# A change to a kernel

A Trainium2 kernel in raw Bass. Each change is traced through the code before it is run; then its result is given, and at the end why.

## The inputs

From the reference program:

~~~python
D_MODEL = 2048
BATCH = 1
SEQ = 512
DEPTH = 1
N_META = 16
MIX_WIDTH = D_MODEL
RWKV_WIDTH = MIX_WIDTH // 2
RWKV_HEAD_DIM = 64
RWKV_HEADS = RWKV_WIDTH // RWKV_HEAD_DIM
RWKV_LORA_W = 64
RWKV_LORA_A = 64
RWKV_SHIFT_COLS = 3 * RWKV_WIDTH + RWKV_LORA_W + RWKV_LORA_A
RWKV_COLS = RWKV_SHIFT_COLS + RWKV_WIDTH
DIFF_WIDTH = MIX_WIDTH - RWKV_WIDTH
DIFF_HEAD_DIM = 64
DIFF_V_DIM = 2 * DIFF_HEAD_DIM
DIFF_HEADS = DIFF_WIDTH // DIFF_V_DIM
DIFF_COLS = 4 * DIFF_WIDTH
IN_COLS = RWKV_COLS + DIFF_COLS
ROPE_THETA = 10000.0
Q_BLOCK = 128
NORM_EPS = 1e-6
GN_EPS = 64e-5
SUBLN_EPS = 1e-5
kernel_name = "hymba_rwkv7_diffattn_hybrid"
_drawn_inputs = setup_inputs
def setup_inputs(seed: int = 0) -> dict:
    key = jax.random.key(seed)
    ks = jax.random.split(key, 24)
    f32 = jnp.float32
    nrm = lambda k, shape, s: jax.random.normal(k, shape, f32) * s
    H, Dh = RWKV_HEADS, RWKV_HEAD_DIM
    return {
        "x": nrm(ks[0], (BATCH, SEQ, D_MODEL), 1.0),
        "meta_tokens": nrm(ks[1], (N_META, D_MODEL), 1.0),
        "pre_norm_w": 1.0 + nrm(ks[2], (DEPTH, D_MODEL), 0.05),
        "w_in": nrm(ks[3], (DEPTH, D_MODEL, IN_COLS), D_MODEL ** -0.5),
        "rwkv_mu": jax.random.uniform(ks[4], (DEPTH, RWKV_SHIFT_COLS), f32, 0.0, 1.0),
        "rwkv_w0": jax.random.uniform(ks[5], (DEPTH, RWKV_WIDTH), f32, -3.0, 1.0),
        "rwkv_w_up": nrm(ks[6], (DEPTH, RWKV_LORA_W, RWKV_WIDTH), 0.1),
        "rwkv_a0": nrm(ks[7], (DEPTH, RWKV_WIDTH), 0.1),
        "rwkv_a_up": nrm(ks[8], (DEPTH, RWKV_LORA_A, RWKV_WIDTH), 0.1),
        "rwkv_k_k": 0.85 + nrm(ks[9], (DEPTH, RWKV_WIDTH), 0.05),
        "rwkv_k_a": 1.0 + nrm(ks[10], (DEPTH, RWKV_WIDTH), 0.05),
        "rwkv_r_k": nrm(ks[11], (DEPTH, H, Dh), 0.1),
        "rwkv_gn_w": 1.0 + nrm(ks[12], (DEPTH, RWKV_WIDTH), 0.05),
        "rwkv_gn_b": nrm(ks[13], (DEPTH, RWKV_WIDTH), 0.01),
        "diff_lam_q1": nrm(ks[14], (DEPTH, DIFF_HEAD_DIM), 0.1),
        "diff_lam_k1": nrm(ks[15], (DEPTH, DIFF_HEAD_DIM), 0.1),
        "diff_lam_q2": nrm(ks[16], (DEPTH, DIFF_HEAD_DIM), 0.1),
        "diff_lam_k2": nrm(ks[17], (DEPTH, DIFF_HEAD_DIM), 0.1),
        "diff_subln_w": 1.0 + nrm(ks[18], (DEPTH, DIFF_V_DIM), 0.05),
        "w_out": nrm(ks[19], (DEPTH, MIX_WIDTH, D_MODEL), MIX_WIDTH ** -0.5),
        "post_norm_w": 1.0 + nrm(ks[20], (DEPTH, D_MODEL), 0.05),
    }
def setup_inputs(seed=0):
    import zlib
    import numpy as np
    out = dict(_drawn_inputs(seed))
    spreads = {}
    factors = {'rwkv_k_k': 200.0,
     'rwkv_gn_b': 35.274,
     'diff_lam_q1': 200.0,
     'diff_subln_w': 9.322,
     'rwkv_a0': 4.271,
     'rwkv_k_a': 3.654,
     'rwkv_gn_w': 3.952,
     'diff_lam_q2': 3.097}
    for name, (base, spread) in spreads.items():
        noise = np.random.default_rng([zlib.crc32(name.encode()), seed]).standard_normal(out[name].shape)
        drawn = base * np.exp(spread * noise) if base else spread * noise
        out[name] = __import__('jax').numpy.asarray(drawn.astype(out[name].dtype))
    for name, factor in factors.items():
        out[name] = (out[name] * factor).astype(out[name].dtype)
    return out
~~~

## The kernel

This version passes the check below. Parts that the changes do not touch are left out, as marked.

~~~python
import math
import numpy as np
import concourse.bass as bass
from concourse import mybir
from contextlib import ExitStack
F32 = mybir.dt.float32
F32R = mybir.dt.float32r
F16 = mybir.dt.float16
ALU = mybir.AluOpType
ACT = mybir.ActivationFunctionType
AX = mybir.AxisListType.X
P = 128
D = 2048
SEQ = 512
META = 16
L = SEQ + META
KT = D // P
RW = 1024
NP_ = RW // P
HD = 64
CH = 64
PAD = CH - META
TP = PAD + L
NC = TP // CH
TG = 5
TPX = TG * P
GC = 3
NG = NC // GC
SC = NC - 1
# ... lines 30 to 45 left out
EPS, GN_EPS, SUB_EPS = 1e-6, 64e-5, 1e-5
# ... lines 47 to 49 left out
PC = {}
# ... lines 51 to 53 left out
    PC[_name] = _n
    _n += _rows
N_PAR = _n
NORM_ORDER = (4, 0, 1, 2, 3)
def constants():
# ... lines 59 to 61 left out
    ident = (s == t).astype(np.float32)
    col = np.arange(CH)[None, :]
    masks = np.concatenate([s % CH < col, s % CH <= col], 1).astype(np.float32)
    centre = ident - same / CH
    block = same.astype(np.float32)
    heads = np.stack([(i < HD), (i >= HD)], 1).astype(np.float32)
# ... lines 68 to 92 left out
def hybrid_layer(nc, x, meta_tokens, pre_norm_w, w_in, rwkv_mu, rwkv_w0, rwkv_w_up, rwkv_a0, rwkv_a_up,
# ... lines 94 to 96 left out
    with ctx:
        def sb(name, shape, dt=F32):
            return ctx.enter_context(nc.sbuf_tensor(name, shape, dt))
        def sem(name):
            return ctx.enter_context(nc.semaphore(name))
# ... lines 102 to 109 left out
        par = sb("par", [P, N_PAR])
        om_mu = sb("om_mu", [P, 25])
        half_w0 = sb("half_w0", [P, 8])
        half_a0 = sb("half_a0", [P, 8])
        half_ka = sb("half_ka", [P, 8])
        om_ka = sb("om_ka", [P, 8])
# ... lines 116 to 118 left out
        lora = sb("lora", [P, TPX])
        xk = sb("xk", [P, TP])
        xv = sb("xv", [P, TP])
        xr = sb("xr", [P, TP])
# ... lines 123 to 125 left out
        t512b = tanh_g[:]
        ARENA = 16192
        arena = sb("arena", [P, ARENA])
        taken = {}
        def carve(stage, name, n, dt=F32):
            at = taken.get(stage, 0)
            words = n if dt is F32 else n // 2
            taken[stage] = at + words
            assert taken[stage] <= ARENA, (stage, name, taken[stage])
            v = arena[:, at:at + words]
            return v if dt is F32 else v.bitcast(dt)
        ysum = carve("rwkv", "ysum", SEQ)
        t512 = carve("rwkv", "t512", SEQ)
        gn_small = carve("rwkv", "gn_small", 8)
        gn_pow = carve("rwkv", "gn_pow", 8)
        wu = au = carve("rwkv", "wu_au", P)
        ew = carve("rwkv", "ew", NC * (CH + 1))
        ew3 = ew.rearrange("p (c t) -> p c t", c=NC)
        w_ends = [carve("rwkv", f"w_end{b}", NC) for b in range(2)]
        kk_small = carve("rwkv", "kk_small", 2 * TG)
        kk_pow = carve("rwkv", "kk_pow", 2 * TG)
        rkp = carve("rwkv", "rkp", TPX)
        tmp = carve("rwkv", "tmp", TPX)
        ar = carve("rwkv", "ar", NC * 2 * P)
        ar3 = ar.rearrange("p (c t) -> p c t", c=NC)
        ar5 = ar.rearrange("p (c k h t) -> p c k h t", c=NC, k=2, h=2)
        bk = carve("rwkv", "bk", NC * P).rearrange("p (c t) -> p c t", c=NC)
# ... lines 153 to 160 left out
        state0 = carve("rwkv", "state0", HD)
        g_sb = carve("rwkv", "g_sb", P)
        top, bottom = slice(0, HD), slice(HD, P)
        halves = (top, bottom)
# ... lines 165 to 173 stand in the diff
        x16 = carve("rwkv", "x16", GC * P, F16)
        xt16 = carve("rwkv", "xt16", GC * P, F16)
        z16 = carve("rwkv", "z16", GC * P, F16)
        r16 = z16
        taken["start"] = 3 * SEQ + TPX
# ... lines 179 to 214 left out
        def c32v(name):
            at, w = C32[name]
            return c32[:, at:at + w]
        def c16v(k):
            return c16[:, k * P:(k + 1) * P]
        ident, ident16 = c32v("ident"), c16v(0)
# ... lines 221 to 223 left out
        tiles = [ctx.enter_context(nc.psum_tensor(f"tile{b}", [P, 1024], F32)) for b in range(2)]
        ma = ctx.enter_context(nc.psum_tensor("ma", [P, 1024], F32))
        mb = ctx.enter_context(nc.psum_tensor("mb", [P, 1024], F32))
        S = {}
        def s(name):
            if name not in S:
                S[name] = sem(name)
# ... lines 231 to 249 stand in the diff
        def inv_at(g, step):
            return INV_AT + INV_SPAN * g + INV_SPAN * step / INV_STEPS
        def level_at(g, l, step):
            return inv_at(g, LEVEL_AT + LEVEL_STEP * (l - 1) + step)
# ... lines 254 to 257 left out
        def chunk_home(i, ch, late=0):
            return ch + GC * ((i - late) % 2) if ch >= NC - GC else ch
        def w_end_of(i, late=0):
            return w_ends[(i - late) % 2]
        def groups_so_far(i, g, late=0):
            return i * NG + (g + 1 - NG * (1 + late))
        def chunks_so_far(i, ch, late=0):
            return (i - 1 - late) * NC + ch + 1
        def states_so_far(i, ch, late=0):
            return (i - 1 - late) * SC + ch + 1
        def kept_so_far(i, ch, late=0):
# ... lines 269 to 285 stand in the diff
            return 12 if gn else 0
        def attn_at(gn, qi):
            return 20.5 + 12.2 * qi if gn else 6.5 + 13.0 * qi
        def mixed(i):
            return ymix[:, i, :]
        def column(table, at, i):
            return table[:, at + i:at + i + 1]
# ... lines 293 to 338 left out
        def _(sp):
# ... lines 340 to 362 left out
            def body(i, proj, work, gn):
                if proj is None:
                    return
                first = 0 if proj == "rwkv" else NP_
# ... lines 367 to 412 left out
        def _(pe):
            mm = nc.tensor.matmul
# ... lines 415 to 432 left out
            for k in range(KT + LORA_LAG):
# ... lines 434 to 443 left out
                if k >= LORA_LAG:
# ... lines 445 to 447 left out
                    last = feature_tile(tiles[0], h, h, c, True)
                    if c == UK - 1:
                        last.then_inc(s("unit_used"), 1)
# ... lines 451 to 517 stand in the diff
                        last = mm(ma[:, h * 512 + c * P:h * 512 + (c + 1) * P].rearrange("p (k t) -> p k t", k=2),
                                  bk[rows, cs[c], :], ar5[rows, cs[c], :, h, :], start=True, stop=True)
                last.then_inc(s("ab_done"), 1)
                yield inv_at(g, TURN_AT)
# ... lines 522 to 526 left out
                for l in range(1, LEVELS):
# ... lines 528 to 539 left out
                    if l == 1:
# ... lines 541 to 543 left out
                        last.then_inc(s("bk_turned"), 1)
# ... lines 545 to 575 left out
            def chain_pe(i, g, late, work, gn):
                b = g % 2
                n = groups_so_far(i, g, late)
                for c in range(GC):
                    ch = g * GC + c
                    m = chunks_so_far(i, ch, late)
                    home = suv[:, chunk_home(i, ch, late), :]
                    yield chain_at(g, 3 * c, late, work)
# ... lines 584 to 596 stand in the diff
                            pe.wait_ge(s("y_taken"), n - 1)
                    o = mb[:, 0:P]
                    yo = mb[:, 512 + c * P:512 + (c + 1) * P]
                    mm(o, ar3[:, ch, 0:P], home, start=True, stop=True).then_inc(s("g_done"), 1)
                    if ch > 0:
                        mm(yo, home, ar3[:, ch, P:2 * P], start=True, stop=False)
                    yield chain_at(g, 3 * c + 1, late, work)
                    pe.wait_ge(s("g_taken"), m)
                    mm(o, t_t[b][:, c * P:(c + 1) * P], g_sb, start=True, stop=True).then_inc(s("u_done"), 1)
# ... lines 606 to 611 left out
                    if ch > 0:
                        last = mm(yo, home, b_in3[g][:, c, P:2 * P], start=False, stop=True)
                        if c == GC - 1:
                            last.then_inc(s("y_done"), 1)
            def attn_stage_pe(i, gn):
# ... lines 617 to 619 left out
                if gn:
                    pe.wait_ge(s("inv_taken"), NP_ * NG)
                else:
                    pe.wait_ge(s("o_made"), n - 1)
                pe.wait_ge(s("tile_freed"), i * 4)
# ... lines 625 to 672 left out
            def out_feature(n, k, gens=()):
# ... lines 674 to 677 left out
                for t in range(4):
                    y = slice(t * P, (t + 1) * P)
                    mm(banks[t], hn_hi[:, k, y], w_hi[:, k % RING, :], start=(k == 0), stop=False)
                    mm(banks[t], hn_hi[:, k, y], w_lo[:, k % RING, :], start=False, stop=False)
                    last = mm(banks[t], hn_lo[:, k, y], w_hi[:, k % RING, :], start=False, stop=(k == KT - 1))
                    if t == 3:
                        last.then_inc(s("unit_used"), 1)
                    elif k == KT - 1:
# ... lines 686 to 696 stand in the diff
                    pe.wait_ge(s("tile_freed"), N_TILES)
                    for k in range(KT - 1):
                        out_feature(0, k, gens)
# ... lines 700 to 702 left out
                for k in range(16):
                    q, h = divmod(k, UPT)
                    if proj is not None:
                        u = unit_of(i, k)
# ... lines 707 to 714 stand in the diff
                            last = feature_tile(tiles[(q + 1) % 2], h, h, c, FULL[proj][q],
                                                gens if work == "rwkv" else (), k * UK + c)
# ... lines 717 to 738 left out
        def _(act):
            A = nc.scalar.activation
            steps = Steps(act, "act_step")
# ... lines 742 to 754 left out
            for k in range(KT):
                act.wait_ge(s("x_turned"), k + 1)
                o = (ma, mb)[k % 2]
                A(hn_hi[:, k, :], o[:, TURN:TURN + L], ACT.Copy,
                  scale=par[:, PC["pre"] + k:PC["pre"] + k + 1]).then_inc(s("hn_hi_made"), 1)
# ... lines 760 to 771 left out
            act.wait_ge(s("tile_freed"), 1)
# ... lines 773 to 779 left out
            def tile_act(i, proj, work, gn):
                if proj == "rwkv":
                    for q, (xt, mu) in enumerate(((xk, 8), (xv, 16), (xr, 0))):
                        yield 16 * q + 15.5
                        act.wait_ge(s("unit_used"), i * 16 + (8 + 4 * q))
                        if work == "rwkv" and q == 1:
                            act.wait_ge(s("bonus_taken"), i)
                            act.wait_ge(s("v_turned"), i * NV)
                        elif work == "rwkv":
                            act.wait_ge(s("pads_made"), (i - 1) * NG + 1 if q == 0 else i * NG)
                        A(xt[:, PAD:TP], tiles[(q + 1) % 2][:, EDGE:EDGE + L], ACT.Copy,
                          scale=column(om_mu, mu, i)).then_inc(s("x_based"), 1)
                elif work == "attn":
                    for f in range(2):
                        yield 20.8 if gn and f == 0 else 16 * f + 16.3
                        act.wait_ge(s("tile_freed"), i * 4 + (f + 2))
# ... lines 796 to 799 left out
                A(tanh_g[:], tiles[0][:, 0:SEQ], ACT.Tanh, scale=0.5).then_inc(s("gate_tanh"), 1)
            def sq_act(i, work):
                yield SQ_AT
                act.wait_ge(s("tile_freed"), i * 4 + 2)
                if work == "rwkv":
                    act.wait_ge(s("bonus_taken"), i)
                act.wait_ge(s("zeroed"), 1)
                A(rkp[:, 0:TP], xk[:], ACT.Square, scale=column(par, PC["k_k"], i)).then_inc(s("sq_made"), 1)
            def gn_act(i, work):
                n = i - 1
# ... lines 810 to 853 stand in the diff
                b = g % 2
                n = groups_so_far(i, g)
                W = GC * P
                yield inv_at(g, 0.5)
                act.wait_ge(s("ab_done"), n)
                for h, rows in enumerate(halves):
# ... lines 860 to 865 left out
                A(x16, ma[:, 0:W], ACT.Copy).then_inc(s("t0_taken"), 1)
                for l in range(1, LEVELS):
                    vg = v_turn(g, l)
                    if l == 1:
                        yield level_at(g, l, 0.5)
                        act.wait_ge(s("bk_turned"), n)
                        if i > 1:
                            act.wait_ge(s("s_done"), states_so_far(i - 1, min((g + 1) * GC, SC) - 1))
                        w = min(GC, SC - g * GC) * P
                        A(bk_tok[g][:, 0:w], ma[:, 512:512 + w], ACT.Copy).then_inc(s("bk_taken"), 1)
                    elif vg is not None:
                        yield level_at(g, l, 0.5)
                        act.wait_ge(s("v_turned"), (i - 1) * NV + vg + 1)
                        if i > 1:
                            act.wait_ge(s("y_done"), (i - 1) * NG - 1)
                        n_pairs = len(V_PAIRS[vg])
                        m3 = ma[:, 512:512 + n_pairs * P].rearrange("p (c t) -> p c t", c=n_pairs)
                        for h in range(2 - n_pairs, 2):
                            homes = [chunk_home(i, ch + h) for ch in V_PAIRS[vg]]
                            cs = slice(homes[0], homes[-1] + 1, homes[-1] - homes[0] or 1)
# ... lines 886 to 894 left out
            def chain_act(i, g, late, work, gn):
# ... lines 896 to 920 left out
            def attn_act(i, gn):
# ... lines 922 to 926 left out
                        act.wait_ge(s("tile_freed"), i * 4 - 1)
# ... lines 928 to 938 left out
                act.wait_ge(s("tile_freed"), i * 4 + 1)
                A(gate2[:], gate[:], ACT.Copy).then_inc(s("gate_moved"), 1)
                for qi in range(4):
# ... lines 942 to 945 left out
                    for m, o in ((0, ma), (1, mb)):
                        yield base + 3 + m
                        act.wait_ge(s("neg_made"), c * 2 + (m - 1))
                        A(prob[m][:, 0:width], o[:, at:at + width], ACT.Exp, scale=HD ** -0.5,
                          bias=at_neg[:, m:m + 1], accum_out=at_sum[:, m:m + 1]).then_inc(s("exp_made"), 1)
# ... lines 951 to 954 left out
                    A(attn_t[0:META, 512:512 + P], ma[0:META, 512:512 + P], ACT.Copy).then_inc(s("at_taken"), 1)
                    yield base + 11.5
                    act.wait_ge(s("o_taken"), c)
                    A(o_sq, o_sb[:, qi * P:(qi + 1) * P], ACT.Square,
                      accum_out=at_var[:, qi:qi + 1]).then_inc(s("o_squared"), 1)
            def split_y_act():
                act.wait_ge(s("unit_used"), UPT * N_TILES)
                for k in range(KT):
                    yield max(4 * k - 7, -1) if k < KT - 1 else 200
# ... lines 964 to 974 stand in the diff
                    gens.append(split_y_act())
                gens = begin(*gens)
# ... lines 977 to 992 left out
        def _(pool):
# ... lines 994 to 1006 left out
                split_lo(u, u % RING)
            def powed(done, out_, in_, w, name, n):
# ... lines 1009 to 1015 stand in the diff
                powed("var_taken", gn_pow, gn_small, 8, "gn_powed", i - 1)
            def attn_pool(i, gn):
                yield attn_at(gn, 3) + 12.7
                powed("ovar_taken", at_pow, at_var, 4, "o_powed", i - NP_)
            def body(i, proj, work, gn):
# ... lines 1021 to 1038 left out
        def _(dve):
            V = nc.vector
            steps = Steps(dve, "dve_step")
            TT, STT, TS = V.tensor_tensor, V.scalar_tensor_tensor, V.tensor_scalar
# ... lines 1043 to 1093 left out
            for n in range(2):
                steps(TT(lam_p, lam_in[:, 2 * n * HD:(2 * n + 1) * HD], lam_in[:, (2 * n + 1) * HD:(2 * n + 2) * HD],
                         ALU.mult))
                V.reduce_sum(lam_s[:, n:n + 1], lam_p, AX).then_inc(s("lam_dots"), 1)
                dve.wait_ge(s("lam_dots"), n + 1)
            dve.wait_ge(s("lam_exp"), 1)
            steps(TT(lam[:], lam_s[:, 2:3], lam_s[:, 3:4], ALU.subtract))
            steps(TS(lam[:], lam[:], LAM0, None, ALU.add))
            for v in (xk, xv, xr, lora):
                V.memset(v[:, 0:PAD], 0.0)
            V.memset(lora[:, TP:TPX], 0.0)
            for v in b_in:
# ... lines 1106 to 1111 stand in the diff
                lora[:, PAD + 1:TP], ALU.mult, ALU.add).then_inc(s("tile_freed"), 1)
            def tile_dve(i, proj, work, gn):
                for q in range(3):
                    yield 20 if q == 0 and gn and work == "attn" else 16 * q + 15.6
                    o = tiles[(q + 1) % 2]
                    xt = (xk, xv, xr)[q]
                    if proj == "rwkv":
                        dve.wait_ge(s("x_based"), i * 3 + (q + 1))
                        STT(xt[:, PAD + 1:TP], o[:, EDGE:EDGE + L - 1], column(par, (8, 16, 0)[q], i),
                            xt[:, PAD + 1:TP], ALU.mult, ALU.add).then_inc(s("tile_freed"), 1)
                    else:
                        dve.wait_ge(s("unit_used"), i * 16 + (8 + 4 * q))
                        if work == "rwkv" and q == 1:
                            dve.wait_ge(s("bonus_taken"), NP_)
                            dve.wait_ge(s("v_turned"), NP_ * NV)
                        elif work == "rwkv":
                            dve.wait_ge(s("pads_made"), (NP_ - 1) * NG + 1 if q == 0 else NP_ * NG)
# ... lines 1129 to 1134 left out
                        n, at = (L, EDGE) if full else (SEQ, 0)
                        V.tensor_copy(xt[:, 0:n], o[:, at:at + n]).then_inc(s("tile_freed"), 1)
                yield 63.6
                dve.wait_ge(s("gate_tanh"), i + 1)
                STT(gate[:], tanh_g[:], 1.0, tiles[0][:, 0:SEQ], ALU.add, ALU.mult).then_inc(s("tile_freed"), 1)
            def gn_dve(i, work):
# ... lines 1141 to 1150 stand in the diff
                dve.wait_ge(s("gn_scaled"), n)
                steps(STT(t512, t512, column(par, PC["gn_b"], i - 2), dst, ALU.add, ALU.add))
# ... lines 1153 to 1221 stand in the diff
            def inv_dve(i, g):
                b = g % 2
                n = groups_so_far(i, g)
# ... lines 1225 to 1233 left out
                for h, rows in enumerate(halves):
                    ins = masked(b_in5[g][rows, :, :, h, :], rows, h)
                ins.then_inc(s("ab_taken"), 1)
# ... lines 1237 to 1245 left out
                cs = slice(g * GC, (g + 1) * GC)
# ... lines 1247 to 1269 left out
                V.tensor_copy(t_t[b], ma[:, 512:512 + W]).then_inc(s("inv_taken"), 1)
            def chain_dve(i, g, late, work, gn):
                for c in range(GC):
# ... lines 1273 to 1283 left out
                    if ch < SC:
# ... lines 1285 to 1288 left out
                        for rows in halves:
                            dst = suv[rows, chunk_home(i, ch + 1, late), rows]
                            src, w = mb[rows, rows], w_end_of(i, late)[rows, ch:ch + 1]
                            if ch:
                                ins = STT(dst, src, w, state0[rows, :], ALU.mult, ALU.add)
                            else:
                                ins = TS(dst, src, w, None, ALU.mult)
# ... lines 1296 to 1299 left out
                dve.wait_ge(s("tile_freed"), (n + NP_) * 4 + f - 2)
# ... lines 1301 to 1309 left out
            def attn_dve(i, gn):
# ... lines 1311 to 1327 left out
                for qi in range(4):
# ... lines 1329 to 1349 left out
                    V.tensor_copy(o_sb[:, qi * P:(qi + 1) * P], mb[:, 0:P]).then_inc(s("o_taken"), 1)
# ... lines 1351 to 1353 left out
                TS(at_var, at_var, 1.0 / P, SUB_EPS, ALU.mult, ALU.add).then_inc(s("ovar_taken"), 1)
# ... lines 1355 to 1357 left out
                TT(o3, o3, at_pow.unsqueeze(2).broadcast_to([P, 4, P]), ALU.mult).then_inc(s("o_scaled"), 1)
# ... lines 1359 to 1361 left out
                STT(mixed(i - 1), gate2[:], gate_sub[:], ma[:, 0:SEQ], ALU.mult, ALU.mult).then_inc(s("o_made"), 1)
            def split_y_dve():
                for k in range(KT):
                    yield max(4 * k - 7, -1) + 0.1 if k < KT - 1 else 200
                    dve.wait_ge(s("y_hi"), k + 1)
# ... lines 1367 to 1379 stand in the diff
            steps.clear()
            iterations(body)
            dve.wait_ge(s("post_in"), 16)
            def taken_out(n, t):
                cols = slice(n * SEQ, (n + 1) * SEQ)
                dve.wait_ge(s("out_sq"), 4 * n + t + 1)
                TT(proj_out[:, t, cols], out_banks(n)[t], post_b[:, cols], ALU.mult).then_inc(s("out_taken"), 1)
            def total(t):
                dve.wait_ge(s("out_sq"), 12 + t + 1)
                TS(sq_tot[:, t:t + 1], sq_sum[:, 4 * t + 3:4 * t + 4], 1.0 / D, sq_three[:, t:t + 1], ALU.mult,
                   ALU.add).then_inc(s("tot_made"), 1)
            def rows_out(t):
                dve.wait_ge(s("tot_powed"), t + 1)
                dve.wait_ge(s("out_taken"), 12 + t + 1)
                for cols in LAST_COLS[t]:
                    STT(proj_out[:, t, cols], proj_out[:, t, cols], sq_tot[:, 4 + t:5 + t], x_again[t][:, cols],
                        ALU.mult, ALU.add).then_inc(s("out_made"), 1)
# ... lines 1397 to 1417 left out
def kernel(**inputs):
# ... lines 1419 to 1423 left out
    for name, a in [(n, inputs[n]) for n in INPUTS] + list(tables.items()):
        a = np.ascontiguousarray(a)
        arrays[name] = a
        args.append(nc.dram_tensor(name, a.shape, mybir.dt.from_np(a.dtype), kind="ExternalInput").ap())
# ... lines 1428 to 1431 left out
~~~

## The check

Each version is built for the chip and then run in the instruction-level simulator with its race detector on. The run must end, and the outputs must be finite and agree with the reference within bounds. A version can fail by a data race, a semaphore race, a deadlock, NaN or inf, wrong values, a read of memory that it has not written, or a refusal by the build. The simulator fills memory that was never written with NaN and refuses most reads of bytes that still belong to an earlier tile. The race detector takes semaphore waits and drains, with what follows from them, as order. Queue order serves between TensorE's matmuls and transposes, except in the row-tile case below; on another engine it does not order a compute instruction's write after an earlier compute instruction's read, whatever the distance. It also counts as data races, when nothing orders them, two engines on one PSUM bank and 32-partition quadrant, reads included; two matmuls from different row tiles of one tiling mode into one bank and quadrant; and two Pool instructions in which different Q7 cores both read or both write the same 16 partitions, the cores being counted from each operand's start partition. A wait on an engine's compute instruction covers its earlier compute instructions. Most reads of SBUF or PSUM bytes last written under another tensor's name are refused, padding included.

## Change 1, to the kernel above

~~~diff
--- before.py
+++ after.py
@@ -165,9 +165,6 @@
         emi = carve("rwkv", "emi", TPX)
         kk = carve("rwkv", "kk", TP)
         kp = carve("rwkv", "kp", TP)
-        shared = taken["rwkv"]
-        tha = carve("rwkv", "tha", TP)
-        taken["rwkv"] = shared
         lv = carve("rwkv", "lv", (LEVELS - 1) * GC * P, F16)
         ab_hi = carve("rwkv", "ab_hi", GC * P, F16)
         ab_lo = carve("rwkv", "ab_lo", GC * P, F16)
@@ -231,19 +228,20 @@
             return S[name]
         arrived = [sem(f"arrived{b}") for b in range(RING)]
         block = ctx.enter_context(nc.Block())
-        INV_AT, INV_SPAN, INV_STEPS = 11.5, 17.2, 15.19
-        CHAIN_FROM, CHAIN_STEP = 4.97, 0.97
-        TURN_AT, LEVEL_AT, LEVEL_STEP = 2.5, 3.5, 1.94
+        INV_AT, INV_SPAN, INV_STEPS = 0.6, 21.1, 15.19
+        CHAIN_FROM, CHAIN_STEP = 4.7, 1.0
+        TURN_AT, LEVEL_AT, LEVEL_STEP = 2.2, 3.2, 2.0
         LATE_AT, LATE_STEP = 0.85, 0.7
-        GN_AT, GN_TURN = 25.2, 8
-        BONUS_AT, BONUS_DVE = 12.8, 15.3
-        GATE_AT = 38.5
+        GN_AT, GN_TURN = 18.5, 8
+        GATE_AT = 33.5
         ROPE_AT = (26, 39.5)
-        STAGE_DVE = (3.8, 5.03, 6, 6.7, 7.3, 7.9)
-        REST_DVE = (8.58, 9.3, 10, 10.6)
         LORA_LAG = 4
-        NORM_AT, LORA_AT, KK_AT = 62.6, 0.2, 2.4
-        SQ_AT = 60
+        SQ_AT = 26
+        NORM_AT, LORA_AT, KK_AT = 34.6, 36.4, 39.4
+        SCAN_AT, KK_DVE, E_AT = 37.6, 40.1, 40.6
+        KEY_AT, B_AT, PADS_AT = 42.2, 43.4, 48.4
+        AR_AT, RKP_AT, BONUS_AT, BONUS_DVE = 52.4, 56.6, 58.4, 59.6
+        MIDDLE_AT, LAST_AT = 4.0, 20.5
         LEVEL_1 = 1.6
         MASK_AFTER = (2, 3)
         LAST_COLS = [[slice(0, D)]] * 3 + [[slice(0, D // 2), slice(D // 2, D)]]
@@ -269,17 +267,18 @@
             return (i - 1 - late) * KEPT + ch
         def v_turn(g, l):
             return l - 2 if g == 0 and 2 <= l < 2 + NV else None
-        def rwkv_work(i, work, gn, stage, group_norm, inverse, chain):
+        def rwkv_work(i, work, gn, group_norm, inverse, chain):
             gens = []
             if gn:
                 gens += [chain(i, NG - 1, 1, work, gn), group_norm(i, work)]
             if work == "rwkv":
-                gens.append(stage(i, gn))
                 for g in range(NG):
                     if g < NG - 1:
                         gens.append(chain(i, g, 0, work, gn))
                     gens.append(inverse(i, g))
             return gens
+        def gn_home(work):
+            return tiles[1] if work == "rwkv" else mb
         def gn_at(work):
             return GN_AT if work == "rwkv" else 8.5
         def attn_stage_at(gn):
@@ -451,67 +450,64 @@
             pe.wait_ge(s("const16_in"), 16)
             def gn_pe(i, work):
                 n = i - 1
+                o = gn_home(work)
                 yield gn_at(work) + 2
                 if work == "rwkv":
-                    pe.wait_ge(s("a_made"), i)
+                    pe.wait_ge(s("tile_freed"), i * 4 + 2)
                 pe.wait_ge(s("y_taken"), n * NG)
                 pe.wait_ge(s("s_taken"), n * SC)
-                mm(mb[:, 0:SEQ], c32v("centre"), ysum, start=True, stop=True).then_inc(s("centre_done"), 1)
+                mm(o[:, 0:SEQ], c32v("centre"), ysum, start=True, stop=True).then_inc(s("centre_done"), 1)
                 yield gn_at(work) + 4
                 pe.wait_ge(s("centre_taken"), n * 2)
                 for m in range(4):
-                    last = mm(mb[:, 512 + 2 * m:514 + 2 * m], t512b[:, m * P:(m + 1) * P], c32v("heads_mean"),
+                    last = mm(o[:, 512 + 2 * m:514 + 2 * m], t512b[:, m * P:(m + 1) * P], c32v("heads_mean"),
                               start=True, stop=True)
                 last.then_inc(s("var_done"), 1)
                 yield gn_at(work) + GN_TURN
                 pe.wait_ge(s("gn_spread"), n)
                 for m in range(4):
-                    last = nc.tensor.transpose(mb[:, 512 + m * P:512 + (m + 1) * P], t512b[:, m * P:(m + 1) * P],
+                    last = nc.tensor.transpose(o[:, 512 + m * P:512 + (m + 1) * P], t512b[:, m * P:(m + 1) * P],
                                                ident)
                 last.then_inc(s("gn_turned"), 1)
-            def norm_pe(i, work):
+            def stage_pe(i):
+                n = i + 1
+                o = tiles[0]
+                z, a = (wu[0:HD, :], lora[0:HD, :]), (au[HD:P, :], lora[HD:P, :])
                 yield NORM_AT
-                pe.wait_ge(s("sq_made"), i + 1)
-                if work == "rwkv":
-                    pe.wait_ge(s("s_taken"), states_so_far(i, 2 * GC - 1))
-                for m in range(TG):
-                    last = mm(mb[:, 2 * m:2 * m + 2], rkp[:, m * P:(m + 1) * P], c32v("heads"), start=True, stop=True)
-                last.then_inc(s("n2_done"), 1)
-            def stage_pe(i, gn):
-                n = i
-                yield LORA_AT
-                if gn:
-                    pe.wait_ge(s("inv_taken"), n * NG - NG)
-                    pe.wait_ge(s("y_taken"), n * NG - (NG + 1))
+                pe.wait_ge(s("tile_freed"), i * 4 + 3)
+                pe.wait_ge(s("sq_made"), n)
                 pe.wait_ge(s("lora_made"), 1)
                 pe.wait_ge(s("lora_w_in"), n * 32)
+                for at, (up, down) in ((512, z), (2 * TG, a)):
+                    last = mm(o[:, at:at + META], up, down[:, PAD:CH], start=True, stop=True)
+                last.then_inc(s("meta_low_done"), 1)
+                for m in range(TG):
+                    last = mm(o[:, 2 * m:2 * m + 2], rkp[:, m * P:(m + 1) * P], c32v("heads"), start=True, stop=True)
+                last.then_inc(s("n2_done"), 1)
+                yield LORA_AT
+                pe.wait_ge(s("meta_low_taken"), n)
                 pe.wait_ge(s("n2_taken"), n)
-                for at, w in ((0, 512), (512, TP - 512)):
-                    for o, up, rows, done in ((ma, wu, slice(0, HD), "z_done"), (mb, au, slice(HD, P), "a_done")):
-                        last = mm(o[:, at:at + w], up[rows, :], lora[rows, at:at + w], start=True, stop=True)
-                        if at:
-                            last.then_inc(s(done), 1)
+                for at, (up, down), done in ((0, z, "z_done"), (512, a, "a_done")):
+                    mm(o[:, at:at + SEQ], up, down[:, CH:TP], start=True, stop=True).then_inc(s(done), 1)
                 yield KK_AT
-                pe.wait_ge(s("tile_freed"), i * 4 + 1)
+                pe.wait_ge(s("z_tanh"), n)
+                pe.wait_ge(s("a_made"), n)
                 pe.wait_ge(s("kk_spread"), n)
                 for m in range(TG):
-                    last = nc.tensor.transpose(tiles[0][:, m * P:(m + 1) * P], emi[:, m * P:(m + 1) * P], ident)
+                    last = nc.tensor.transpose(o[:, m * P:(m + 1) * P], emi[:, m * P:(m + 1) * P], ident)
                 last.then_inc(s("kk_turned"), 1)
                 yield BONUS_AT
+                pe.wait_ge(s("tile_freed"), i * 4 + 4)
                 pe.wait_ge(s("rkp_made"), n)
-                pe.wait_ge(s("kk_made"), n)
-                mm(mb[:, 0:SEQ], c32v("block"), rkp[:, CH:TP], start=True, stop=True).then_inc(s("bonus_done"), 1)
+                mm(tiles[1][:, 0:SEQ], c32v("block"), rkp[:, CH:TP], start=True, stop=True).then_inc(s("bonus_done"), 1)
             def inv_pe(i, g):
                 n = groups_so_far(i, g)
                 cs = [g * GC + c for c in range(GC)]
                 bl = lambda v, c: v[:, c * P:(c + 1) * P]
                 bank = lambda k, c: ma[:, k * 512 + c * P:k * 512 + (c + 1) * P]
                 yield inv_at(g, 0)
-                if g == 0:
-                    pe.wait_ge(s("pads_made"), (i - 1) * NG + 1)
-                    pe.wait_ge(s("z_tanh"), i)
-                else:
-                    pe.wait_ge(s("pads_made"), (i - 1) * NG + g + 1)
+                pe.wait_ge(s("pads_made"), n)
+                if n > 1:
                     pe.wait_ge(s("inv_taken"), n - 1)
                 for c in range(GC):
                     for h, rows in enumerate(halves):
@@ -584,13 +580,8 @@
                     if c == 0:
                         pe.wait_ge(s("inv_taken"), n)
                         pe.wait_ge(s("k_masked"), 2 * n)
-                        if late and work == "rwkv":
-                            pe.wait_ge(s("bonus_taken"), i)
                         if g == 0:
                             pe.wait_ge(s("state_zeroed"), i)
-                            pe.wait_ge(s("bonus_taken"), i)
-                            if gn:
-                                pe.wait_ge(s("gn_scaled"), i - 1)
                     if ch > 0:
                         pe.wait_ge(s("s_taken"), states_so_far(i, ch - 1, late))
                         if g > 0 and c == 0:
@@ -686,11 +677,11 @@
                         last.then_inc(s("rows_done"), 1)
                     upto(gens, 4 * k + t)
             def body(i, proj, work, gn):
-                gens = rwkv_work(i, work, gn, stage_pe, gn_pe, inv_pe, chain_pe)
+                gens = rwkv_work(i, work, gn, gn_pe, inv_pe, chain_pe)
                 if work == "attn":
                     gens += [attn_stage_pe(i, gn), attn_pe(i, gn)]
                 if proj == "rwkv":
-                    gens.append(norm_pe(i, work))
+                    gens.append(stage_pe(i))
                 gens = begin(*gens)
                 if proj is None:
                     upto(gens, -1)
@@ -707,8 +698,12 @@
                         g = i * 4 + (q + 1)
                         if h == 0 and (i or q):
                             pe.wait_ge(s("tile_freed"), g - 1)
-                            if work == "rwkv" and q == 1:
-                                pe.wait_ge(s("kk_made"), i)
+                            if work == "rwkv" and q == 0:
+                                pe.wait_ge(s("bonus_taken"), i)
+                            if work == "rwkv" and gn and q == 2:
+                                pe.wait_ge(s("gn_scaled"), i - 1)
+                            if proj == "rwkv" and q == 3:
+                                pe.wait_ge(s("kk_made"), i + 1)
                         pe.wait_ge(s("lo_done"), u + 1)
                     for c in range(UK):
                         if proj is not None:
@@ -810,44 +805,57 @@
                 yield gn_at(work) + 2.5
                 act.wait_ge(s("centre_done"), n)
                 act.wait_ge(s("tile_freed"), i * 4 + 1)
-                A(t512, mb[:, 0:SEQ], ACT.Copy).then_inc(s("centre_taken"), 1)
-                A(t512b, mb[:, 0:SEQ], ACT.Square).then_inc(s("centre_taken"), 1)
+                A(t512, gn_home(work)[:, 0:SEQ], ACT.Copy).then_inc(s("centre_taken"), 1)
+                A(t512b, gn_home(work)[:, 0:SEQ], ACT.Square).then_inc(s("centre_taken"), 1)
                 yield gn_at(work) + 6
                 act.wait_ge(s("gn_powed"), n)
                 A(t512b.rearrange("p (m d) -> p m d", d=HD), gn_pow.unsqueeze(2).broadcast_to([P, 8, HD]),
                   ACT.Copy).then_inc(s("gn_spread"), 1)
-            def stage_act(i, gn):
-                n = i
-                yield 0.5
+            def stage_act(i):
+                n = i + 1
+                yield NORM_AT + 0.9
+                act.wait_ge(s("zeroed"), 1)
+                if i:
+                    act.wait_ge(s("pads_made"), (i - 1) * NG + 1)
+                    act.wait_ge(s("rkp_made"), i)
+                act.wait_ge(s("meta_low_done"), n)
+                A(tmp[:, PAD:CH], tiles[0][:, 512:512 + META], ACT.Tanh, scale=0.5,
+                  bias=column(half_w0, 0, i))
+                act.wait_ge(s("n2_taken"), n)
+                A(kp[:, PAD:CH], tiles[0][:, 2 * TG:2 * TG + META], ACT.Tanh, scale=0.5,
+                  bias=column(half_a0, 0, i)).then_inc(s("meta_low_taken"), 1)
+                yield LORA_AT + 0.6
+                act.wait_ge(s("z_done"), n)
+                A(tmp[:, CH:TP], tiles[0][:, 0:SEQ], ACT.Tanh, scale=0.5,
+                  bias=column(half_w0, 0, i)).then_inc(s("z_tanh"), 1)
+                act.wait_ge(s("a_done"), n)
+                A(kp[:, CH:TP], tiles[0][:, 512:512 + SEQ], ACT.Tanh, scale=0.5,
+                  bias=column(half_a0, 0, i)).then_inc(s("a_made"), 1)
+                yield KK_AT - 0.8
                 act.wait_ge(s("kk_powed"), n)
                 A(emi.rearrange("p (m d) -> p m d", d=HD), kk_pow.unsqueeze(2).broadcast_to([P, 2 * TG, HD]),
                   ACT.Copy).then_inc(s("kk_spread"), 1)
-                yield 0.8
-                act.wait_ge(s("z_done"), n)
-                act.wait_ge(s("zeroed"), 1)
-                A(tmp[:, PAD:TP], ma[:, PAD:TP], ACT.Tanh, scale=0.5,
-                  bias=column(half_w0, 0, i - 1)).then_inc(s("z_tanh"), 1)
-                yield 1.5
-                act.wait_ge(s("a_done"), n)
-                act.wait_ge(s("zeroed"), 1)
-                A(tha, mb[:, 0:TP], ACT.Tanh, scale=0.5, bias=column(half_a0, 0, i - 1)).then_inc(s("a_made"), 1)
-                yield 3.4
+                yield E_AT
                 act.wait_ge(s("cum_made"), n)
                 act.wait_ge(s("kk_turned"), n)
-                if gn:
-                    act.wait_ge(s("ends_made"), n - 1)
-                    act.wait_ge(s("pads_made"), (n - 1) * NG)
+                if i:
+                    act.wait_ge(s("ends_made"), i)
+                    act.wait_ge(s("pads_made"), i * NG)
                 cum = tmp[:, 0:TP]
                 A(emi[:, 0:TP], cum, ACT.Exp, scale=-1.0).then_inc(s("e_made"), 1)
                 A(ew3[:, :, 1:], cum.rearrange("p (c t) -> p c t", c=NC), ACT.Exp).then_inc(s("e_made"), 1)
-                yield 14.5
-                if n > 2:
-                    act.wait_ge(s("s_taken"), (n - 2) * SC)
+                yield B_AT + 0.6
+                act.wait_ge(s("b_made"), n)
+                A(kp[:, 0:TP], kp[:, 0:TP], ACT.Identity, scale=column(half_ka, 0, i),
+                  bias=column(om_ka, 0, i)).then_inc(s("k_scaled"), 1)
+                if i > 1:
+                    act.wait_ge(s("s_taken"), (i - 1) * SC)
                 act.wait_ge(s("e_made"), n * 2)
-                A(w_end_of(i), ew3[:, :, CH], ACT.Copy).then_inc(s("ends_made"), 1)
+                A(w_end_of(n), ew3[:, :, CH], ACT.Copy).then_inc(s("ends_made"), 1)
+            def gate_act(i, gn):
                 yield GATE_AT
                 if gn:
-                    act.wait_ge(s("y_made"), n - 1)
+                    act.wait_ge(s("y_made"), i - 1)
                 act.wait_ge(s("tile_freed"), i * 4 + 1)
                 A(gate2[:], gate[:], ACT.Copy).then_inc(s("gate_moved"), 1)
             def inv_act(i, g):
@@ -964,11 +972,13 @@
                     act.wait_ge(s("y_made" if k < NP_ else "o_made"), k % NP_ + 1)
                     A(hn_hi[:, k, 0:SEQ], ymix[:, k, :], ACT.Copy).then_inc(s("y_hi"), 1)
             def body(i, proj, work, gn):
-                gens = rwkv_work(i, work, gn, stage_act, gn_act, inv_act, chain_act)
+                gens = rwkv_work(i, work, gn, gn_act, inv_act, chain_act)
                 if work == "attn":
                     gens.append(attn_act(i, gn))
+                if work == "rwkv":
+                    gens.append(gate_act(i, gn))
                 if proj == "rwkv":
-                    gens.append(sq_act(i, work))
+                    gens += [sq_act(i, work), stage_act(i)]
                 if proj is not None:
                     gens.append(tile_act(i, proj, work, gn))
                 else:
@@ -1009,7 +1019,7 @@
                 pool.wait_ge(s(done), n)
                 T(out_[:, 0:w], in_[:, 0:w], power[:, 0:w], ALU.pow).then_inc(s(name), 1)
             def norm_pool(i):
-                yield NORM_AT
+                yield NORM_AT - 1.5
                 powed("n2_taken", kk_pow, kk_small, 2 * TG, "kk_powed", i + 1)
             def gn_pool(i, work):
                 yield gn_at(work) + 5
@@ -1106,6 +1116,7 @@
                 V.memset(v, 0.0)
             V.memset(rkp[:, TP:TPX], 0.0)
             V.memset(tmp[:, 0:PAD], 0.0)
+            V.memset(kp[:, 0:PAD], 0.0)
             V.memset(ew3[:, :, 0:1], 1.0).then_inc(s("zeroed"), 1)
             dve.wait_ge(s("lora_base"), 1)
             STT(lora[:, PAD + 1:TP], tiles[0][:, EDGE:EDGE + L - 1], par[:, PC["mu_l"]:PC["mu_l"] + 1],
@@ -1141,10 +1152,10 @@
                 n = i - 1
                 yield gn_at(work) + 4.5
                 dve.wait_ge(s("var_done"), n)
-                TS(gn_small, mb[:, 512:520], GN_EPS, None, ALU.add).then_inc(s("var_taken"), 1)
+                TS(gn_small, gn_home(work)[:, 512:520], GN_EPS, None, ALU.add).then_inc(s("var_taken"), 1)
                 yield gn_at(work) + GN_TURN + 0.5
                 dve.wait_ge(s("gn_turned"), n)
-                STT(t512, t512, column(par, PC["gn_w"], i - 2), mb[:, 512:1024], ALU.mult,
+                STT(t512, t512, column(par, PC["gn_w"], i - 2), gn_home(work)[:, 512:1024], ALU.mult,
                     ALU.mult).then_inc(s("gn_scaled"), 1)
                 yield gn_at(work) + GN_TURN + 2
                 dst = mixed(i - 2)
@@ -1153,69 +1164,73 @@
                 yield gn_at(work) + GN_TURN + 3.5
                 dve.wait_ge(s("gate_moved"), n)
                 STT(dst, gate2[:], 0.5, t512, ALU.mult, ALU.mult).then_inc(s("y_made"), 1)
-            def norm_dve(i):
-                yield NORM_AT + 0.3
-                dve.wait_ge(s("n2_done"), i + 1)
-                TS(kk_small, mb[:, 0:2 * TG], 1e-24, None, ALU.max).then_inc(s("n2_taken"), 1)
-            def stage_dve(i, gn):
-                n = i
-                yield 1.2
+            e0, e1 = ew3[:, :, 0:CH], ew3[:, :, 1:CH + 1]
+            def by_chunk(v):
+                return v[:, 0:TP].rearrange("p (c t) -> p c t", c=NC)
+            def ar_pads(cs):
+                for h, rows in enumerate(halves):
+                    STT(ar5[rows, cs, 0, h, :], by_chunk(kk)[rows, cs], -1.0, e0[rows, cs], ALU.mult, ALU.mult)
+                    ins = TT(ar5[rows, cs, 1, h, :], by_chunk(xr)[rows, cs], e1[rows, cs], ALU.mult)
+                    if h == 0:
+                        yield 0.5
+                ins.then_inc(s("pads_made"), 1)
+            def stage_dve(i):
+                n = i + 1
+                yield NORM_AT + 0.8
+                dve.wait_ge(s("n2_done"), n)
+                TS(kk_small, tiles[0][:, 0:2 * TG], 1e-24, None, ALU.max).then_inc(s("n2_taken"), 1)
+                yield SCAN_AT
+                dve.wait_ge(s("meta_low_taken"), n)
                 dve.wait_ge(s("z_tanh"), n)
                 steps(TS(tmp[:, PAD:TP], tmp[:, PAD:TP], 1.0, -0.5 * C_DECAY, ALU.add, ALU.mult))
                 V.tensor_tensor_scan(tmp[:, 0:TP], inside, tmp[:, 0:TP], 0.0, ALU.mult,
                                      ALU.add).then_inc(s("cum_made"), 1)
-                e0, e1 = ew3[:, :, 0:CH], ew3[:, :, 1:CH + 1]
-                c3 = lambda v: v[:, 0:TP].rearrange("p (c t) -> p c t", c=NC)
-                yield 2.9
+                yield KK_DVE
                 dve.wait_ge(s("kk_turned"), n)
-                STT(kk, xk[:], column(par, PC["k_k"], i - 1), tiles[0][:, 0:TP], ALU.mult, ALU.mult).then_inc(s("kk_made"), 1)
-                yield STAGE_DVE[0]
+                STT(kk, xk[:], column(par, PC["k_k"], i), tiles[0][:, 0:TP], ALU.mult, ALU.mult).then_inc(s("kk_made"), 1)
+                yield B_AT
+                dve.wait_ge(s("e_made"), n * 2)
                 dve.wait_ge(s("a_made"), n)
-                steps(TS(kp, tha, column(half_ka, 0, i - 1), column(om_ka, 0, i - 1), ALU.mult, ALU.add))
-                yield STAGE_DVE[1]
-                steps(TT(kp, kp, xk[:], ALU.mult))
-                yield STAGE_DVE[2]
-                dve.wait_ge(s("e_made"), n * 2)
                 dve.wait_ge(s("kk_made"), n)
-                steps(STT(tmp[:, 0:TP], tha, 1.0, kk, ALU.add, ALU.mult))
-                def k_pads(cs):
-                    for h, rows in enumerate(halves):
-                        TT(bk[rows, cs, halves[1 - h]], c3(kp)[rows, cs], c3(emi)[rows, cs], ALU.mult)
-                def b_pads(cs):
-                    for h, rows in enumerate(halves):
-                        ins = STT(bk[rows, cs, rows], c3(tmp)[rows, cs], 0.5, c3(emi)[rows, cs], ALU.mult, ALU.mult)
-                    ins.then_inc(s("bk_made"), 1)
-                def ar_pads(cs):
-                    for h, rows in enumerate(halves):
-                        STT(ar5[rows, cs, 0, h, :], c3(kk)[rows, cs], -1.0, e0[rows, cs], ALU.mult, ALU.mult)
-                        ins = TT(ar5[rows, cs, 1, h, :], c3(xr)[rows, cs], e1[rows, cs], ALU.mult)
-                    ins.then_inc(s("pads_made"), 1)
-                first, middle, last_, rest = slice(0, GC), slice(GC, 2 * GC), slice(2 * GC, NC), slice(GC, NC)
-                yield STAGE_DVE[3]
-                k_pads(first)
-                yield STAGE_DVE[4]
-                b_pads(first)
-                yield STAGE_DVE[5]
-                ar_pads(first)
-                yield REST_DVE[0]
-                k_pads(rest)
-                yield REST_DVE[1]
-                b_pads(rest)
-                yield REST_DVE[2]
-                STT(rkp[:, 0:TP], xr[:], column(par, PC["r_k"], i - 1), kp, ALU.mult,
+                STT(tmp[:, 0:TP], kp, 1.0, kk, ALU.add, ALU.mult).then_inc(s("b_made"), 1)
+                yield B_AT + 2
+                dve.wait_ge(s("k_scaled"), n)
+                TT(kp, kp, xk[:], ALU.mult).then_inc(s("k_made"), 1)
+                yield PADS_AT
+                dve.wait_ge(s("k_made"), n)
+                dve.wait_ge(s("b_made"), n)
+                if i:
+                    dve.wait_ge(s("bk_turned"), i * NG)
+                for h, rows in enumerate(halves):
+                    TT(bk[rows, :, halves[1 - h]], by_chunk(kp)[rows], by_chunk(emi)[rows], ALU.mult)
+                    yield PADS_AT + 0.9 * (2 * h + 1)
+                    STT(bk[rows, :, rows], by_chunk(tmp)[rows], 0.5, by_chunk(emi)[rows], ALU.mult, ALU.mult)
+                    yield PADS_AT + 0.9 * (2 * h + 2)
+                yield AR_AT
+                if i:
+                    dve.wait_ge(s("u_done"), (i - 1) * NC + GC)
+                for late in ar_pads(slice(0, GC)):
+                    yield AR_AT + late
+                yield RKP_AT
+                STT(rkp[:, 0:TP], xr[:], column(par, PC["r_k"], i), kp, ALU.mult,
                     ALU.mult).then_inc(s("rkp_made"), 1)
-                yield REST_DVE[3]
-                ar_pads(middle)
                 yield BONUS_DVE
                 dve.wait_ge(s("bonus_done"), n)
-                TT(mixed(i - 1), mb[:, 0:SEQ], xv[:, CH:TP], ALU.mult).then_inc(s("bonus_taken"), 1)
-                yield inv_at(0, 12.8)
+                TT(mixed(i), tiles[1][:, 0:SEQ], xv[:, CH:TP], ALU.mult).then_inc(s("bonus_taken"), 1)
+            def rest_dve(i, gn):
+                yield MIDDLE_AT
                 if gn:
-                    dve.wait_ge(s("u_done"), (n - 1) * NC)
-                ar_pads(last_)
+                    dve.wait_ge(s("y_done"), (i - 1) * NG - 1)
+                for late in ar_pads(slice(GC, 2 * GC)):
+                    yield MIDDLE_AT + late
+                yield LAST_AT
+                if gn:
+                    dve.wait_ge(s("u_done"), (i - 1) * NC)
+                for late in ar_pads(slice(2 * GC, NC)):
+                    yield LAST_AT + late
                 yield chain_at(0, 0, 0, work="rwkv") - 0.5
                 if gn:
-                    dve.wait_ge(s("y_done"), (n - 1) * NG)
+                    dve.wait_ge(s("y_done"), (i - 1) * NG)
                 for rows in halves:
                     ins = V.memset(suv[rows, 0, rows], 0.0)
                 ins.then_inc(s("state_zeroed"), 1)
@@ -1367,13 +1382,15 @@
                     TT(hn_lo[:, k, 0:SEQ], ymix[:, k, :], hn_hi[:, k, 0:SEQ].bitcast(F32),
                        ALU.subtract).then_inc(s("y_lo"), 1)
             def body(i, proj, work, gn):
-                gens = rwkv_work(i, work, gn, stage_dve, gn_dve, inv_dve, chain_dve)
+                gens = rwkv_work(i, work, gn, gn_dve, inv_dve, chain_dve)
                 if work == "attn":
                     gens.append(attn_dve(i, gn))
                     if proj is not None:
                         gens.append(next_rope(i))
+                if work == "rwkv":
+                    gens.append(rest_dve(i, gn))
                 if proj == "rwkv":
-                    gens.append(norm_dve(i))
+                    gens.append(stage_dve(i))
                 gens.append(tile_dve(i, proj, work, gn) if proj is not None else split_y_dve())
                 upto(begin(*gens), 1000)
                 steps.clear()
~~~

### Trace

1. Hunks in order.
 - `tha` is dropped; `kp` now holds that tanh. Timing constants move.
 - `rwkv_work` loses its stage generator; `gn_home` picks `tiles[1]` or `mb`.
 - PE: group norm goes to `o = gn_home(work)`. `norm_pe` and `stage_pe` merge, one iteration earlier (`n = i + 1`), on `tiles[0]`, with new `meta_low_done`/`meta_low_taken`. The bonus moves to `tiles[1]`. `inv_pe` and `chain_pe` lose waits, and `body` gains three.
 - ACT: `stage_act(i)` writes `tmp`, `kp`, `emi`, `ew`, `w_end`; `gate_act` is split off.
 - Pool: `norm_pool` moves to `NORM_AT - 1.5`.
 - DVE: a `kp` pad memset, a new `stage_dve`, and `rest_dve` for the middle and last `ar` pads. `bk_made` goes; `b_made`, `k_scaled`, `k_made` arrive.

2. `tiles[0]` occupancy. Tile q uses `tiles[(q+1)%2]`, so q=1 and q=3 use `tiles[0]`. The lora tile gives `tile_freed` 1, so q=1 of trip i brings it to 4i+3, which is exactly the wait at 34.6. The next writer, q=3, waits `kk_made` i+1, the last read of `tiles[0]` in the stage. For i=0 the numbers are 3 and 1. Both ends close.

3. Banks inside the stage. The meta z goes to columns 512:528 (bank 1) from row tile 0; the meta a goes to 10:26 (bank 0) from row tile 64; n2 goes to 0:10. Is there a bank clash? The two row tiles take different banks, and n2 contracts over 128 rows, another tiling mode. ACT reads bank 1 after `meta_low_done` while n2 writes bank 0. Before its bank 0 read it waits `n2_taken`, which DVE increments after its own read. The main z and a matmuls wait `meta_low_taken` and `n2_taken`, then swap banks (z in 0, a in 1). The transposes into 0:640 wait `z_tanh` and `a_made`. The Trainium skill says `first_mm` clears bits and not data, and every group here is a single start/stop matmul, so the earlier numbers survive.

4. `tiles[1]`. Group norm waits `tile_freed` 4i+2 (q=0 freed) and ends with `gn_scaled` at 27; PE waits `gn_scaled` i-1 before q=2. The bonus waits 4i+4 (q=2 freed), and the next q=0 waits `bonus_taken` i, with i bonuses done. For the trip with attention projections, `tile_dve` still increments per q. The removed `bonus_taken` and `gn_scaled` waits guarded `mb`, which neither uses during "rwkv" work.

5. Semaphore counts. `pads_made`: the stage in trip i-1 adds one, and `rest_dve` in trip i adds two, giving (i-1)*3+1, +2, +3; `inv_pe` waits n=(i-1)*3+g+1. The increment sits after the `for h` loop of `ar_pads`, so once per call. `w_end_of(n)` with n=i+1 waits `s_taken` (i-1)*SC, covering work i-1, the earlier user of that buffer. No remaining `bk_made` wait is printed; the left-out lines cannot be judged.

6. Stage buffers. `tmp` and `kp` are overwritten by ACT after `rkp_made` i, which on DVE follows the `bk` reads of both. `emi` follows that wait too, and its Exp follows `kk_turned`. In `kp`, the Identity runs after `b_made`, the DVE multiply after `k_scaled`, and the pad writes after `k_made`. `rkp`: the Square waits `bonus_taken` i, and the DVE write follows `kk_turned`, after PE's n2 read.

7. Values in the pads. `kp[:, 0:PAD]` starts 0; Identity turns it into `om_ka`; times `xk` pad 0 gives 0 again. `tmp` pad becomes (0+1)*kk pad = 0. The next scan therefore starts from zeros. The columns are now `i`, matching `n = i + 1`; `mixed(i)` matches the former `mixed(i-1)`. Products and signs are unchanged.

8. `ar`, `bk`, `kk` reuse. First `ar` group: `u_done` (i-1)*9+3 is work i's chunk 2, behind the reads of `ar3` for both output matmuls. Middle: `y_done` (i-1)*3-1 is work i-1's second group. Last: `u_done` (i-1)*9. `bk`: `bk_turned` 3i covers every group; ACT's consumer at about 47.9 precedes DVE's wait at 48.4, so PE's turn need not lie behind it. `kk` rewritten on DVE at 40.1 after DVE's own reads at 20.5: does anything order write after read? `kk_turned` follows PE's wait on `tile_freed` 4i+3, incremented by DVE at 31.6, after those reads. That closes it.

9. `xr`. DVE writes it at 47.6 (`tile_freed` 4i+4) and reads it at 52.4 in `ar_pads`. Is there a wait between? `k_made` and `b_made` are earlier increments, and for i=0 no other wait is printed. Four full pad operations separate them. The Trainium skill says one intervening DVE operation removes the measured stale read, and the check's stated exception for distance concerns a write after a read. The values are thus in place; an ordering complaint is possible but not shown. The rewrite of `xr` by ACT waits `pads_made` 3i, and `xk` and `xv` keep their waits.

10. Progress. Pool blocks at 33.1 for `n2_taken`, produced by PE at 34.6 and DVE at 35.4. PE is then inside unit 8 (32 to 36), whose `lo_done` is asked at its start, so Pool must have split through unit 8 first; the Pool loop is not printed in full. ACT at 35.5 waits on DVE at 35.4. PE at 36.4 waits on ACT at 35.5. Each wait points to an earlier slot.

11. Start-up. The `kp` memset lies in the arena shared with the start buffers, as the `tmp` memset already does; the lines ordering those are not printed. The weight load for `wu_au` is likewise unprinted; the stage needs `lora_w_in` 32 already in trip 0.

12. Weighing. No certain fault appears. The riskiest access is the same-engine read of `xr` in the first `ar_pads`, separated by four operations; next is the early `kp` memset. The reuse of `tiles[0]` closes by the `kk_made` wait of i+1. A pass is the likelier forecast, with a data race as the main alternative.

Verdict before the run: it passes the check (chance of passing: 69 in 100).

### Result

The version failed with a data race.

~~~text
RaceCondition: Single-core race (core 0)
READ(xr) without proper synchronization with prior op WRITE(xr) which is DVE instruction #63, but this READ is only synchronized with DVE instructions through #62.
Prior Instruction I-15223 : DVE TensorScalarPtr wait:S[x_based]>=3 out=[dt.float32@xr_set+49:[[576, 128], [1, 527]]] in=[dt.float32@tile1_set+248:[[1024, 128], [1, 527]], dt.float32@par_set:[[98, 128], [1, 1]], dt.float32@xr_set+49:[[576, 128], [1, 527]]] op0=AluOpType.mult reverse0=False op1=AluOpType.add reverse1=False apply_transpose=False is_tensor_scalar_addr=False is_scalar_tensor_tensor=True is_tensor_tensor_scan=False negate_second_output=False  update:S[tile_freed]++1
Current Instruction I-15231 : DVE TensorTensor out=[dt.float32@arena_set+3199:[[16192, 64], [256, 3], [1, 64]]] in=[dt.float32@xr_set:[[576, 64], [1, 192]], dt.float32@arena_set+1169:[[16192, 64], [65, 3], [1, 64]]] op=AluOpType.mult 
~~~

## Trying a fix

Step 9 found it: DVE #63, the `xr` write waiting `x_based`>=3, raises `tile_freed` to `i * 4 + 4`, while `ar_pads` is ordered only through #62. A wait for that count ahead of the first `ar_pads` supplies the order, also for `rkp` and `rest_dve`.

~~~diff
--- before.py
+++ after.py
@@ -1208,4 +1208,5 @@
                     yield PADS_AT + 0.9 * (2 * h + 2)
                 yield AR_AT
+                dve.wait_ge(s("tile_freed"), i * 4 + 4)
                 if i:
                     dve.wait_ge(s("u_done"), (i - 1) * NC + GC)
~~~

The lora tile gives 1 and q=0, 1, 2 give 4i+2, 4i+3, 4i+4, so the wait names exactly the `xr` write, which DVE issued at 47.6, before 52.4; it cannot block on anything later. The other stage reads printed already have waits. What remains is a second fault that first shows from trip 1, where `ar`, `bk` and the buffers are reused, or in left-out lines. A pass is likelier. Chance of passing: 80 in 100.

The patched version passed the check.

The pass confirms that the wait closes the reported pair and shows no second fault behind it; the patched version was not run on a chip. It cures the fault: the wait is a real one, placed after the `xr` write and before the first `ar_pads`. It gives up no part of the change, only DVE's freedom to begin those `ar` operations before the write completes. No other printed place needs mending.

## Why change 1 failed

The check's rule decides: waits and drains order, and the message applies it to a DVE read after a DVE write. Before the change, `kk_turned` followed PE's `tile_freed` `i * 4 + 1` one trip later, which covered the previous trip's `xr` write, number 4i. On a chip, harm is unlikely: the Trainium skill's VectorE page says that one intervening DVE operation removed the measured stale read; five intervene.

The trace in hindsight. Step 9 found the exact pair and then set it aside: "Four full pad operations separate them." It granted that an ordering complaint was possible, but let a measured silicon effect weigh against the check's rule, and read the stated remark on a write after a read as if distance could serve a read after a write. Distance is neither a wait nor a drain. Five operations intervene: those four on `bk` and the STT on `kk`.

Comparing 45.4, the slot of the `k_made` increment, with 47.6 for the `xr` write shows that in trip 0 the latest printed wait stops short of that write. Step 8 had already used the right method, following `kk_turned` back to 4i+3; the same chain shows that 4i+4 is missing.

The step named only i=0 as lacking another wait. For later trips the printed `bk_turned` and `u_done` waits are not shown to carry 4i+4 either; other DVE waits, in `inv_dve` and `chain_dve`, are left out, so those trips without the added wait are not settled here. Step 12 ranked this as the riskiest access yet forecast a pass.

Step 10's "Each wait points to an earlier slot." does not hold for its own Pool wait, placed at 33.1 for a DVE increment at 35.4; the patched version passed, so no deadlock came of it.

To carry over. When a stage is moved into the trip that produces its inputs, recompute for each read of a buffer that the same engine wrote which increment the waits before it cover. For this check, on an engine other than TensorE, intervening operations do not replace a wait or a drain.
